# A change to a kernel

A Trainium2 kernel in Tile. Each change is traced through the code before it is run; then its result is given, and at the end why.

## The inputs

From the reference program:

~~~python
D_MODEL = 1024
BATCH = 1
SEQ = 1024
DEPTH = 1
DEC_BATCH = 8
DEC_SEQ = 1
PAST_LEN = 2048
PAGE_SIZE = 128
HEAD_DIM = 64
HEADS_PER_GROUP = 4
GROUPS = ((128, 1), (512, 4), (2048, 16))
N_GROUPS = len(GROUPS)
N_HEADS = HEADS_PER_GROUP * N_GROUPS
ATTN_WIDTH = N_HEADS * HEAD_DIM
ATTN_OUT_WIDTH = HEADS_PER_GROUP * HEAD_DIM
ROT_DIM = HEAD_DIM // 4
ROPE_THETA = 500000.0
C_CONV = D_MODEL
CONV_WIDTH = 31
D_FF = 2816
FFN_CONV_WIDTH = 3
EPS = 1e-6
NEG = -1e30
IN_WIDTH = 2 * C_CONV + 3 * ATTN_WIDTH + 2 * D_MODEL
SPLITS = (C_CONV, 2 * C_CONV, 2 * C_CONV + ATTN_WIDTH, 2 * C_CONV + 2 * ATTN_WIDTH,
          2 * C_CONV + 3 * ATTN_WIDTH, 2 * C_CONV + 3 * ATTN_WIDTH + D_MODEL)
kernel_name = 'hybrid_conformer_conv_dilated_swa_convffn_step'
_drawn_inputs = setup_inputs
def setup_inputs(seed: int = 0) -> dict:
    key = jax.random.key(seed)
    ks = iter(jax.random.split(key, 32))
    def nrm(shape, scale):
        return scale * jax.random.normal(next(ks), shape, jnp.float32)
    L = DEPTH
    w0, w1, w2 = GROUPS[0][0], GROUPS[1][0], GROUPS[2][0]
    kvs = lambda w: (L, DEC_BATCH, min(w, PAST_LEN), HEADS_PER_GROUP, HEAD_DIM)
    return {
        'x_prompt': nrm((BATCH, SEQ, D_MODEL), 1.0),
        'x_sample': nrm((DEC_BATCH, DEC_SEQ, D_MODEL), 1.0),
        'state_conv': nrm((L, DEC_BATCH, CONV_WIDTH - 1, C_CONV), 0.5),
        'cache_k_w128': nrm(kvs(w0), 1.0),
        'cache_v_w128': nrm(kvs(w0), 1.0),
        'cache_k_w512': nrm(kvs(w1), 1.0),
        'cache_v_w512': nrm(kvs(w1), 1.0),
        'cache_k_w2048': nrm(kvs(w2), 1.0),
        'cache_v_w2048': nrm(kvs(w2), 1.0),
        'state_ffn_conv': nrm((L, DEC_BATCH, FFN_CONV_WIDTH - 1, 2 * D_FF), 1.0),
        'g_mix': 1.0 + nrm((L, D_MODEL), 0.05),
        'w_in': nrm((L, D_MODEL, IN_WIDTH), D_MODEL ** -0.5),
        'w_dw': nrm((L, CONV_WIDTH, C_CONV), CONV_WIDTH ** -0.5),
        'b_dw': nrm((L, C_CONV), 0.02),
        'ln_g': 1.0 + nrm((L, C_CONV), 0.05),
        'ln_b': nrm((L, C_CONV), 0.02),
        'w_conv_out': nrm((L, C_CONV, D_MODEL), C_CONV ** -0.5),
        'w_attn_out': nrm((L, ATTN_OUT_WIDTH, D_MODEL), ATTN_OUT_WIDTH ** -0.5),
        'w_out': nrm((L, D_MODEL, D_MODEL), D_MODEL ** -0.5),
        'g_ffn': 1.0 + nrm((L, D_MODEL), 0.05),
        'w_up': nrm((L, D_MODEL, 2 * D_FF), D_MODEL ** -0.5),
        'w_fdw': nrm((L, FFN_CONV_WIDTH, 2 * D_FF), FFN_CONV_WIDTH ** -0.5),
        'b_fdw': nrm((L, 2 * D_FF), 0.02),
        'w_down': nrm((L, D_FF, D_MODEL), D_FF ** -0.5),
        'g_final': 1.0 + nrm((D_MODEL,), 0.05),
    }
def setup_inputs(seed=0):
    import zlib
    import numpy as np
    out = dict(_drawn_inputs(seed))
    spreads = {}
    factors = {'b_dw': 4.141, 'ln_g': 2.758, 'ln_b': 8.0, 'b_fdw': 4.031}
    for name, (base, spread) in spreads.items():
        noise = np.random.default_rng([zlib.crc32(name.encode()), seed]).standard_normal(out[name].shape)
        drawn = base * np.exp(spread * noise) if base else spread * noise
        out[name] = __import__('jax').numpy.asarray(drawn.astype(out[name].dtype))
    for name, factor in factors.items():
        out[name] = (out[name] * factor).astype(out[name].dtype)
    return out
~~~

## The kernel

This version passes the check below. Parts that the changes do not touch are left out, as marked.

~~~python
from collections import deque
from contextlib import ExitStack
import numpy as np
import concourse.bass as bass
import concourse.tile as tile
from concourse import mybir
from concourse._compat import with_exitstack
F32 = mybir.dt.float32
F32R = mybir.dt.float32r
AF = mybir.ActivationFunctionType
ALU = mybir.AluOpType
AX = mybir.AxisListType
P = 128
DM = 1024
SEQ = 1024
NS = 8
T = SEQ + NS
NC3 = 3
CW = T // NC3
KB = DM // P
DFF = 2816
NPAIR = DFF // P
EPS = 1e-6
NEG = -1e30
DILS = (1, 4, 16)
WINS = (128, 512, 2048)
SLOT = 1056
NSLOT = 31
WB = 3
PSA = {"mm": 4, "s": 2, "t": 1, "o": 1}
PSB = {"s": 1, "t": 1}
FB = 2
ZB = 2
GB = 4
LOW = 100000
EARLY = 300
GAPS = (2, 0, 3)
LAG = 1
PACE = 3
LD = 9
RATES = (4.5, 4, 4)
OMAJOR = 2
B_RATE = 1
TAPS = ((0, 512), (512, SEQ))
HALF = 64
OW = 2 * HALF + 4
CHUNKS = ((0, 2), (2, 6), (6, 10), (10, 14), (14, 18), (18, 22))
@with_exitstack
def trunk_step(ctx: ExitStack, tc: tile.TileContext, A: dict):
    nc = tc.nc
    PS = bass.MemoryType.PSUM
    DR = bass.MemoryType.DRAM
    const = ctx.enter_context(tc.tile_pool(name="const", bufs=1))
    wp = ctx.enter_context(tc.tile_pool(name="wp", bufs=2))
    blk = ctx.enter_context(tc.tile_pool(name="blk", bufs=NSLOT))
    small = ctx.enter_context(tc.tile_pool(name="small", bufs=2))
    dram = ctx.enter_context(tc.tile_pool(name="dram", bufs=1, space=DR))
    psb = [tc.alloc_tile_pool(name="psa", bufs=1, space=PS)]
    ph = [tc.alloc_tile_pool(name="ph0", bufs=2)]
    def scratch(name, tag, w=4 * P):
        return ph[0].tile([P, w], F32, tag=tag, name=name)
    def slot(name, dt=F32, w=T):
        return blk.tile([P, SLOT], dt, tag="blk", name=name)[:, :w]
    psn = [PSA]
    def bank(name, tag="mm"):
        return psb[0].tile([P, 512], F32, tag=tag, name=name, bufs=psn[0][tag])
    def wide(name):
        return psb[0].tile([P, NC3, 512], F32, tag="wide", name=name, bufs=2)
    def half_wide(name):
        return psb[0].tile([P, 512], F32, tag="wide", name=name, bufs=2)
    def v3(ap):
        return ap.rearrange("p (a b) -> p a b", a=NC3)
    later, second, taps = deque(), deque(), deque()
    def advance(queue):
        while queue:
            if callable(queue[0]):
                queue.popleft()()
                return
            try:
                next(queue[0])
                return
            except StopIteration:
                queue.popleft()
    def pump():
        for _ in range(1 + len(later) // LD):
            advance(later)
        for _ in range(B_RATE):
            advance(second)
        rate[1] += rate[0]
        while rate[1] >= 1:
            advance(taps)
            rate[1] -= 1
    rate = [0, 0]
    def drain():
        while later or second or taps:
            pump()
    def cs(c):
        return slice(c * CW, (c + 1) * CW)
    def load_const(name, shape):
        t = const.tile(list(shape), F32, name=f"c_{name}")
        nc.sync.dma_start(t, A[name])
        return t
    def low(n=LOW):
        return tc.high_priority(-n)
    cache_jobs = []
    n_weights = [0]
    anchor = [None]
    def after(first, then):
        if first is not None:
            tc.add_manual_dep(
                then.ins, first.ins.name,
                mybir.DependencyInfo(mybir.DependencyClass.NoSync, mybir.DependencyReason.DATA),
                reason="order",
            )
    def load_w(src, name):
        raw = wp.tile([P, 1024], F32, tag="raw", name=f"raw_{name}")
        d = nc.sync.dma_start(raw, src)
        hi = wp.tile([P, 1024], F32R, tag="hi", name=f"hi_{name}", bufs=WB)
        lo = wp.tile([P, 1024], F32R, tag="lo", name=f"lo_{name}", bufs=WB)
        with tc.high_priority(EARLY):
            nc.scalar.activation(hi, raw, AF.Copy)
            nc.vector.tensor_tensor(out=lo, in0=raw, in1=hi.bitcast(F32), op=ALU.subtract)
        n_weights[0] += 1
        if n_weights[0] % PACE == 0 and cache_jobs:
            dst, s = cache_jobs.pop(0)
            after(d, nc.sync.dma_start(dst, s))
        return hi, lo
    def product(ps, w, off, xh, xl, c, ks=None):
        n = len(xh)
        for k in ks or range(n):
            wh = w[0][:, (off + k) * P:(off + k + 1) * P]
            wl = w[1][:, (off + k) * P:(off + k + 1) * P]
            nc.tensor.matmul(ps[:, :CW], wh, xh[k][:, cs(c)], start=(k == 0), stop=False)
            nc.tensor.matmul(ps[:, :CW], wh, xl[k][:, cs(c)], start=False, stop=False)
            nc.tensor.matmul(ps[:, :CW], wl, xh[k][:, cs(c)], start=False, stop=(k == n - 1))
    def mm_blocks(jobs, xh, xl):
        for c in range(NC3):
            for w, off, name, evac in jobs:
                ps = bank(f"{name}_{c}")
                product(ps, w, off, xh, xl, c)
                evac(c, ps[:, :CW])
                pump()
    def mm_wide(jobs, xh, xl, order):
        tiles = [wide(name) for _, _, name, _ in jobs]
        for j, c in order:
            w, off, _, evac = jobs[j]
            product(tiles[j][:, c, :], w, off, xh, xl, c)
            if c == NC3 - 1:
                evac(tiles[j][:, :, :CW])
    ONE = ((0, 0), (0, 1), (0, 2))
    def split(src, hi, lo):
        nc.scalar.activation(hi, src, AF.Copy)
        nc.vector.tensor_tensor(out=lo, in0=src, in1=hi.bitcast(F32), op=ALU.subtract)
    mean_col = const.tile([P, 1], F32, name="mean_col")
    nc.vector.memset(mean_col, 1.0 / DM)
    eps_col = const.tile([P, 1], F32, name="eps_col")
    nc.vector.memset(eps_col, EPS)
    onesm = const.tile([P, P], F32, name="onesm")
    nc.vector.memset(onesm, 1.0)
    TOFF = (0, 128, 216)
    ALL = (0, 1, 2)
    def token_mean(s_tile, groups, name):
        ps = bank(f"tm_{name}", "t")
        j = 0
        for c in groups:
            for off in TOFF:
                o = c * CW + off
                nc.tensor.matmul(ps[:, j:j + 1], s_tile[:, o:o + P], mean_col, start=True, stop=True)
                j += 1
        return ps[:, :j]
    def rsqrt(ps, tmp):
        y, r, u = tmp
        nc.scalar.activation(y, ps, AF.Sqrt, bias=eps_col)
        nc.vector.reciprocal(r, y)
        nc.vector.scalar_tensor_tensor(u, r, -0.5, r, ALU.mult, ALU.mult)
        nc.vector.scalar_tensor_tensor(y, ps, EPS, u, ALU.add, ALU.mult)
        nc.vector.scalar_tensor_tensor(r, y, 1.5, r, ALU.add, ALU.mult)
        return r
    def token_rstd(ps, name):
        t = small.tile([P, 3, 9], F32, tag="rs", name=f"rs_{name}")
        return rsqrt(ps, [t[:, i, :ps.shape[-1]] for i in range(3)])
    def spread(r, name):
        d = scratch(f"diag_{name}", "sm", 3 * P).rearrange("p (a b) -> p a b", a=3)
        nc.vector.tensor_tensor(
            out=d,
            in0=ident.unsqueeze(1).broadcast_to([P, 3, P]),
            in1=r.unsqueeze(2).broadcast_to([P, 3, P]),
            op=ALU.mult,
        )
        ps = bank(f"sp_{name}", "s")
        for j, off in enumerate(TOFF):
            nc.tensor.matmul(ps[:, off:off + P], onesm, d[:, j, :], start=True, stop=True)
        return ps[:, :CW]
    def add_square(s, x, sl, first, name):
        n = sl.stop - sl.start
        if first:
            nc.scalar.activation(s[:, sl], x[:, sl], AF.Square)
            return
        if n == CW:
            q = scratch(f"sq_{name}", "pr", CW)
        else:
            q = scratch(f"sq_{name}", "ca", T)
        nc.scalar.activation(q, x[:, sl], AF.Square)
        nc.vector.tensor_tensor(out=s[:, sl], in0=s[:, sl], in1=q, op=ALU.add)
    def rms_apply(blocks, c, s, gi, outs_h, outs_l, name):
        rps = spread(token_rstd(token_mean(s, (c,), f"{name}{c}"), f"{name}{c}"), f"{name}{c}")
        rms_rows(blocks, c, rps, gi, outs_h, outs_l, name)
    def rms_rows(blocks, c, rps, gi, outs_h, outs_l, name):
        for k in range(KB):
            t = scratch(f"nrm_{name}{k}{c}", "pk", CW)
            nc.vector.scalar_tensor_tensor(t, blocks[k][:, cs(c)], pv[:, gi, k:k + 1], rps, ALU.mult, ALU.mult)
            split(t, outs_h[k][:, cs(c)], outs_l[k][:, cs(c)])
    x_in = A["xT"]
    w_in = A["w_in"]
    xs = [slot(f"x{k}") for k in range(KB)]
    def load_x(c):
        for k in range(KB):
            nc.sync.dma_start(xs[k][:, cs(c)], x_in[k][:, cs(c)])
    ident = load_const("ident", [P, P])
    pv = load_const("pvec", [P, 7, KB])
    warm = const.tile([P, 1], F32, name="warm")
    nc.scalar.activation(warm, mean_col, AF.Sqrt)
    G_MIX, G_FFN, G_FIN, B_DW, LN_G, LN_B = range(6)
    hh = [slot(f"hh{k}", F32R) for k in range(KB)]
    hl = [slot(f"hl{k}", F32R) for k in range(KB)]
    first_w, x_rows = [], []
    def load_rows(c):
        for off in TOFF:
            x_rows.append(slot(f"xrow{c}{off}", F32, DM))
            nc.sync.dma_start(x_rows[-1], A["x_rows"][c * CW + off:c * CW + off + P])
    def load_first(o, name):
        first_w.append(load_w(w_in[o], name))
    load_first(8, "ag0")
    load_x(0)
    load_first(0, "al0")
    load_first(9, "ag1")
    load_rows(0)
    load_x(1)
    load_rows(1)
    load_x(2)
    load_rows(2)
    x_sum = small.tile([P, 9], F32, tag="mu", name="x_sum")
    def scaled_split(c, g):
        for k in range(KB):
            xk = xs[k][:, cs(c)]
            nc.scalar.activation(hh[k][:, cs(c)], xk, AF.Copy, scale=pv[:, g, k:k + 1])
            nc.vector.scalar_tensor_tensor(hl[k][:, cs(c)], xk, pv[:, g, k:k + 1], hh[k][:, cs(c)].bitcast(F32),
                                           ALU.mult, ALU.subtract)
    def x_rstd(c):
        for i in range(3 * c, 3 * c + 3):
            sq = scratch(f"sq_n1{i}", "ca", T)
            nc.scalar.activation(sq[:, :DM], x_rows[i], AF.Square, scale=DM ** -0.5, accum_out=x_sum[:, i:i + 1])
        return spread(token_rstd(x_sum[:, 3 * c:3 * c + 3], f"n1{c}"), f"n1{c}")
    first_out = [slot("sg0"), slot("u0"), slot("sg1")]
    for c in range(NC3):
        scaled_split(c, G_MIX)
    for c in range(NC3):
        pss = []
        for i, w in enumerate(first_w):
            pss.append(bank(f"first{i}{c}"))
            product(pss[i], w, 0, hh, hl, c)
        rows = scratch(f"rows1{c}", "pr", CW)
        rps = x_rstd(c)
        nc.scalar.activation(rows, rps, AF.Copy)
        for t, ps in zip(first_out, pss):
            nc.vector.tensor_tensor(out=t[:, cs(c)], in0=ps[:, :CW], in1=rows, op=ALU.mult)
        rms_rows(xs, c, rps, G_MIX, hh, hl, "n1")
    wdw = load_const("w_dw", [P, KB, 31])
    wfd = load_const("w_fdw", [P, 2 * NPAIR, 3])
    bfd = load_const("b_fdw", [P, 2 * NPAIR])
    mask_b = load_const("mask_band", [P, 2 * P])
    mask_d = load_const("mask_diag", [P, P])
    sel = load_const("sel", [2 * NS, NS])
    hsum = const.tile([P, KB, NS], F32, name="hsum")
    def history():
        for i in range(2):
            t = slot(f"hist{i}", F32, 960).rearrange("p (k b t) -> p k b t", k=4, b=NS)
            nc.sync.dma_start(t, A["conv_hist"][:, i * 960:(i + 1) * 960].rearrange("p (k b t) -> p k b t", k=4, b=NS))
            yield
            for k in range(4):
                nc.vector.tensor_tensor(out=t[:, k], in0=t[:, k],
                                        in1=wdw[:, 4 * i + k, 0:30].unsqueeze(1).broadcast_to([P, NS, 30]), op=ALU.mult)
                if k % 2:
                    yield
            nc.vector.tensor_reduce(out=hsum[:, 4 * i:4 * i + 4, :], in_=t, op=ALU.add, axis=AX.X)
            yield
    def rows_copy(dst, src, b0, b1, lead, part=(0, 1)):
        s = src[b0:b1, lead:].rearrange("b (p f) -> p b f", p=P)
        d = dst[b0:b1].rearrange("b (p f) -> p b f", p=P)
        n = s.shape[-1] // part[1]
        f = slice(part[0] * n, (part[0] + 1) * n)
        return d[:, :, f], s[:, :, f]
    for w in WINS:
        step, parts = {128: (8, 1), 512: (2, 1), 2048: (1, 2)}[w]
        for kv in "kv":
            for b in range(0, NS, step):
                for part in range(parts):
                    cache_jobs.append(rows_copy(A[f"o_{kv}{w}"], A[f"cache_{kv}{w}"], b, b + step, 256, (part, parts)))
    cache_jobs.append(rows_copy(A["o_convs"], A["state_conv"], 0, NS, DM))
    cache_jobs.append(rows_copy(A["o_ffns"], A["state_ffn"], 0, NS, 2 * DFF))
    u_dram = [dram.tile([P, T], F32, name=f"u_dram{k}") for k in range(KB)]
    c_sum = scratch("c_sum", "ln", T)
    c_dram = [dram.tile([P, T], F32, name=f"c_dram{k}") for k in range(KB)]
    def in_jobs(*jobs):
        mm_blocks([(load_w(w_in[o], name), 0, name, ev) for o, name, ev in jobs], hh, hl)
    def glu(j, sg=None, u=None):
        sg = sg or slot(f"sg{j}")
        u = u or slot(f"u{j}")
        def ev_gate(c, ps):
            nc.scalar.activation(sg[:, cs(c)], ps, AF.Sigmoid)
        def ev_lin(c, ps):
            anchor[0] = nc.vector.tensor_tensor(out=u[:, cs(c)], in0=ps, in1=sg[:, cs(c)], op=ALU.mult)
        def store():
            nc.gpsimd.dma_start(u_dram[j], u)
            nc.gpsimd.dma_start(A["o_u"][j], u[:, SEQ - 30:T])
        return ev_gate, ev_lin, store
    def conv_wide(j):
        w = wdw[:, j, :]
        u = scratch(f"cu{j}", "cu", T)
        nc.gpsimd.dma_start(u, u_dram[j])
        acc = scratch(f"ca{j}", "ca", T)
        nc.gpsimd.tensor_scalar(acc[:, :SEQ], u[:, :SEQ], w[:, 30:31], pv[:, B_DW, j:j + 1], ALU.mult, ALU.add)
        yield
        for d in range(1, 31):
            for a, b in TAPS:
                lo_, hi_ = max(a, d), b
                after(anchor[0], nc.vector.scalar_tensor_tensor(
                    acc[:, lo_:hi_], u[:, lo_ - d:hi_ - d], w[:, 30 - d:31 - d], acc[:, lo_:hi_], ALU.mult, ALU.add))
                yield
        r = small.tile([P, NS], F32, tag="hr", name=f"hr{j}")
        nc.vector.scalar_tensor_tensor(r, u[:, SEQ:T], w[:, 30:31], hsum[:, j, :], ALU.mult, ALU.add)
        nc.vector.tensor_scalar(acc[:, SEQ:T], r, pv[:, B_DW, j:j + 1], None, ALU.add)
        if j == 0:
            nc.scalar.activation(c_sum, acc, AF.Copy)
        else:
            nc.vector.tensor_tensor(out=c_sum, in0=c_sum, in1=acc, op=ALU.add)
        nc.gpsimd.dma_start(c_dram[j], acc)
    glus = [glu(0, *first_out[:2]), glu(1, first_out[2])]
    for t in (first_out[0], first_out[2]):
        nc.scalar.activation(t, t, AF.Sigmoid)
    anchor[0] = nc.vector.tensor_tensor(out=first_out[1], in0=first_out[1], in1=first_out[0], op=ALU.mult)
    for j in range(KB):
        if j > 1:
            glus.append(glu(j))
            in_jobs((8 + j, f"ag{j}", glus[j][0]))
        if j > 0:
            in_jobs((j, f"al{j}", glus[j][1]))
        if j == 0:
            taps.append(history())
            rate[0] = RATES[0]
        glus[j][2]()
        taps.append(conv_wide(j))
        if j == 2:
            rope_c, rope_s = slot("rope_c"), slot("rope_s")
            nc.sync.dma_start(rope_c, A["rope"][0])
            nc.sync.dma_start(rope_s, A["rope"][1])
    def perm(ap, g):
        return ap[:, :SEQ].rearrange("p (m r) -> p r m", r=DILS[g])
    def major(ap, g):
        return ap[:, :SEQ].rearrange("p (r m) -> p r m", r=DILS[g])
    def rope(t, g, name):
# ... lines 362 to 365 left out
        if g == 0:
            nc.vector.tensor_tensor(out=t, in0=t, in1=p, op=ALU.add)
            return t
        r = slot(f"{name}r")
        if True:
            nc.vector.tensor_tensor(out=major(r, g), in0=perm(t, g), in1=perm(p, g), op=ALU.add)
            nc.vector.tensor_tensor(out=r[:, SEQ:T], in0=t[:, SEQ:T], in1=p[:, SEQ:T], op=ALU.add)
        return r
    def copy_to(t, scale):
        def ev(c, ps):
            nc.scalar.activation(t[:, cs(c)], ps, AF.Copy, scale=scale)
        return ev
    o_dram = [[dram.tile([SEQ, OW], F32, name=f"o_dram{g}{p}") for p in range(2)] for g in range(3)]
    ss_dram = [dram.tile([2 * NS, 3, P + 1], F32, name=f"ss_dram{p}") for p in range(2)]
    vn_dram = [dram.tile([NS, 3, P], F32, name=f"vn_dram{p}") for p in range(2)]
    def write_kv(t, g, p, kv):
        if g == 0:
            nc.gpsimd.dma_start(A[f"o_{kv}p128"][p], t[:, SEQ - P:SEQ])
        elif g == 1:
            nc.gpsimd.dma_start(A[f"o_{kv}p512"][p], t[:, :SEQ].rearrange("p (r m) -> p r m", r=4)[:, :, P:])
        else:
            nc.gpsimd.dma_start(A[f"o_{kv}p2048"][p], t[:, :SEQ])
        nc.gpsimd.dma_start(A[f"o_{kv}new"][2 * g + p], t[:, SEQ:T])
    def attention_unit(g, p):
# ... lines 390 to 405 left out
        def values():
            for half in range(2):
                ps = bank(f"vtr{b}{half}", "t")
                for i in range(4):
                    o = (half * 4 + i) * P
                    nc.tensor.transpose(ps[:, i * P:(i + 1) * P], vt[:, o:o + P], ident)
                nc.scalar.activation(v[:, half * 4:half * 4 + 4, :], ps.rearrange("p (i c) -> p i c", c=P), AF.Copy)
            ps = bank(f"vnt{b}", "t")
            nc.tensor.transpose(ps[:NS, :P], vt[:, SEQ:T], ident)
            vn = small.tile([NS, P], F32, tag="vn", name=f"vn{b}", bufs=1)
            nc.vector.tensor_copy(vn, ps[:NS, :P])
            nc.gpsimd.dma_start(vn_dram[p][:, g, :], vn)
        def keys(i):
            prev = (g == 0 and i > 0) or (g == 1 and i % 2 == 1)
            return (2 * P if prev else P), ((i - 1) * P if prev else i * P), prev
        probs, turned = {}, {}
        def scores(i):
            nk, k0, prev = keys(i)
            mask = mask_d if g == 2 else (mask_b if prev else mask_b[:, P:])
            sm = scratch(f"sm{b}{i}", "sm").rearrange("p (h k) -> p h k", h=2)
            mx = ot[:, i, 2 * HALF:2 * HALF + 2]
            den = ot[:, i, 2 * HALF + 2:2 * HALF + 4]
            for h in range(2):
                sps = bank(f"s{b}{i}{h}", "s")
                hs = slice(h * HALF, (h + 1) * HALF)
                nc.tensor.matmul(sps[:, :nk], q[hs, i * P:(i + 1) * P], k[hs, k0:k0 + nk], start=True, stop=True)
                nc.vector.tensor_tensor_reduce(
                    out=sm[:, h, :nk], in0=sps[:, :nk], in1=mask, scale=1.0, scalar=-3e38,
                    op0=ALU.add, op1=ALU.max, accum_out=mx[:, h:h + 1])
            nm = small.tile([P, 2], F32, tag="nm", name=f"nm{b}{i}")
            anchor[0] = nc.vector.tensor_scalar(nm, mx, -1.0, None, ALU.mult)
            probs[i] = scratch(f"pr{b}{i}", "pr").rearrange("p (h k) -> p h k", h=2)
            for h in range(2):
                nc.scalar.activation(probs[i][:, h, :nk], sm[:, h, :nk], AF.Exp, bias=nm[:, h:h + 1],
                                     accum_out=den[:, h:h + 1])
        def turn(i):
            nk = keys(i)[0]
            tps = bank(f"pt{b}{i}", "t")
            for h in range(2):
                for kb in range(nk // P):
                    o = h * nk + kb * P
                    nc.tensor.transpose(tps[:, o:o + P], probs[i][:, h, kb * P:(kb + 1) * P], ident)
            turned[i] = scratch(f"pk{b}{i}", "pk")
            nc.scalar.activation(turned[i][:, :2 * nk], tps[:, :2 * nk], AF.Copy)
        def weigh(i):
            nk, k0, _ = keys(i)
            ops = bank(f"o{b}{i}", "o")
            for h in range(2):
                for kb in range(nk // P):
                    o = h * nk + kb * P
                    nc.tensor.matmul(ops[:, h * HALF:(h + 1) * HALF], turned[i][:, o:o + P],
                                     v[:, k0 // P + kb, h * HALF:(h + 1) * HALF],
                                     start=(kb == 0), stop=(kb == nk // P - 1))
            nc.vector.tensor_copy(ot[:, i, :2 * HALF], ops[:, :2 * HALF])
        def step(t):
            if 0 <= t - 2:
                weigh(t - 2)
            if 0 <= t - 1 < 8:
                turn(t - 1)
            if t < 8:
                scores(t)
        def store():
            if g == 0:
                nc.gpsimd.dma_start(o_dram[g][p].rearrange("(i t) c -> t i c", t=P), ot)
            elif g == 1:
                nc.gpsimd.dma_start(
                    o_dram[g][p].rearrange("(b j r) c -> j r b c", j=P, r=4),
                    ot.rearrange("p (r b) c -> p r b c", b=2))
            else:
                dst = o_dram[g][p].rearrange("(m t a) c -> a m t c", m=HALF, a=2)
                for a in range(2):
                    nc.gpsimd.dma_start(dst[a], ot[a * HALF:(a + 1) * HALF])
        def sample_scores():
# ... lines 479 to 481 left out
            qb = small.tile([P, 2 * NS * (NS + 1)], F32, tag="qb", name=f"qb{b}", bufs=1)
# ... lines 483 to 487 left out
            def products():
                sps = bank(f"ss{b}", "o")
                for i in range(NS):
                    nc.tensor.matmul(sps[:2 * NS, :P + 1], qb[:, i * 2 * NS:(i + 1) * 2 * NS], kc[:, i, :],
                                     start=(i == 0), stop=(i == NS - 1))
                sc = small.tile([2 * NS, P + 1], F32, tag="sc", name=f"sc{b}", bufs=1)
                nc.vector.tensor_copy(sc, sps[:2 * NS, :P + 1])
                nc.gpsimd.dma_start(ss_dram[p][:, g, :], sc)
# ... lines 496 to 504 left out
    def combine(p):
# ... lines 506 to 520 left out
        st = small.tile([P, 8, 8, 2], F32, tag="cmb", name=f"cmb{p}", bufs=1)
# ... lines 522 to 524 left out
        after(anchor[0], nc.vector.tensor_tensor(out=m, in0=mxs[0], in1=mxs[1], op=ALU.max))
# ... lines 526 to 529 left out
        sst = small.tile([2 * NS, 4], F32, tag="sst", name=f"sst{p}")
        nc.vector.tensor_reduce(out=sst[:, 0:1], in_=ssp, op=ALU.max, axis=AX.XY, negate=True)
        nc.scalar.activation(ssp, ssp, AF.Exp, bias=sst[:, 0:1], accum_out=sst[:, 1:2])
# ... lines 533 to 550 left out
        dg = small.tile([2 * NS, 3, 2 * NS], F32, tag="sdg", name=f"sdg{p}")
# ... lines 552 to 567 left out
        ps = bank(f"spt{p}", "t")
        for g in range(3):
            nc.tensor.transpose(ps[:, g * 2 * NS:(g + 1) * 2 * NS], ssp[:, g, :P], ident[:2 * NS, :2 * NS])
        pT = small.tile([P, 3, 2 * NS], F32, tag="spT", name=f"spT{p}")
        nc.vector.tensor_copy(pT, ps[:, :6 * NS].rearrange("p (g c) -> p g c", g=3))
        yield
        ps = bank(f"sdd{p}", "t")
        nc.tensor.matmul(ps[:NS, :6 * NS], sel, dg.rearrange("p g c -> p (g c)"), start=True, stop=True)
        dd = small.tile([NS, 3, 2 * NS], F32, tag="sdd", name=f"sddt{p}")
        nc.vector.tensor_copy(dd, ps[:NS, :6 * NS].rearrange("p (g c) -> p g c", g=3))
        yield
        ps = bank(f"so{p}", "o")
# ... lines 580 to 586 left out
        so = small.tile([P, NS], F32, tag="so", name=f"sot{p}")
# ... lines 588 to 593 left out
    def layer_norm():
        mu = small.tile([P, 9], F32, tag="mu", name="mu")
# ... lines 596 to 630 left out
    sa_dram = [dram.tile([P, T], F32, name=f"sa_dram{k}") for k in range(KB)]
    mb_dram = [dram.tile([P, T], F32, name=f"mb_dram{k}") for k in range(KB)]
    sb_dram = [dram.tile([P, T], F32, name=f"sb_dram{k}") for k in range(KB)]
    last_sig = [None]
    def sig_to(t):
        def ev(c, ps):
            last_sig[0] = nc.scalar.activation(t[:, cs(c)], ps, AF.Sigmoid)
        return ev
    def times(t):
        def ev(c, ps):
            nc.vector.tensor_tensor(out=t[:, cs(c)], in0=ps, in1=t[:, cs(c)], op=ALU.mult)
        return ev
# ... lines 643 to 658 left out
    def swish(k):
        d = c_norm[k]
        after(last_sig[0], nc.scalar.activation(d, d, AF.Silu, scale=pv[:, LN_G, k:k + 1], bias=pv[:, LN_B, k:k + 1]))
        sh.append(slot(f"sh{k}", F32R))
        last_sig[0] = nc.scalar.activation(sh[k], d, AF.Copy)
    def rest(k):
        sl_.append(slot(f"sl{k}", F32R))
        nc.vector.tensor_tensor(out=sl_[k], in0=c_norm[k], in1=sh[k].bitcast(F32), op=ALU.subtract)
# ... lines 667 to 687 left out
    ph[0] = ctx.enter_context(tc.tile_pool(name="ph1", bufs=2))
# ... lines 689 to 696 left out
        def merge(sl, sa=sa, mb=mb, a=a, b=b):
            nc.vector.tensor_tensor(out=mb[:, sl], in0=mb[:, sl], in1=sa[:, sl], op=ALU.add)
            split(mb[:, sl], a[:, sl], b[:, sl])
        def gate(c, ps, ev=times(sa), merge=merge):
            ev(c, ps)
            merge(cs(c))
# ... lines 703 to 708 left out
    NO = 2 * NPAIR
# ... lines 710 to 722 left out
    psb[0] = ctx.enter_context(tc.tile_pool(name="psc", bufs=1, space=PS, reuse_waits="tile"))
    x1 = [slot(f"xr{j}") for j in range(KB)]
    def add_to(t):
        def ev(ps):
            nc.vector.tensor_tensor(out=v3(t), in0=ps, in1=v3(t), op=ALU.add)
        return ev
    s2 = slot("s2")
    def out_job(j):
        nc.sync.dma_start(x1[j], x_in[j])
        return load_w(A["w_out"][j], f"wo{j}"), 0, f"xo{j}", add_to(x1[j])
    END = range(KB - 3, KB)
# ... lines 734 to 737 left out
    last = [out_job(j) for j in END]
    h2h, h2l = mh, ml
    rows2 = slot("rows2")
    for c in range(NC3):
        ps = wide(f"xo_{c}")
# ... lines 743 to 751 left out
        r = token_rstd(token_mean(s2, (c,), f"n2{c}"), f"n2{c}")
        nc.scalar.activation(rows2[:, cs(c)], spread(r, f"n2{c}"), AF.Copy)
    def narrow_conv(o, z, name):
        acc = ph[0].tile([P, T], F32, tag="fa", name=f"{name}c", bufs=FB)
        nc.scalar.activation(acc, z, AF.Identity, scale=wfd[:, o, 2:3], bias=bfd[:, o:o + 1])
        for d, r in ((1, 1), (2, 0)):
            b = acc[:, d:SEQ]
            nc.vector.scalar_tensor_tensor(b, z[:, :SEQ - d], wfd[:, o, r:r + 1], b, ALU.mult, ALU.add)
        nc.vector.scalar_tensor_tensor(acc[:, SEQ:], z[:, SEQ:], wfd[:, o, 2:3], fpre[:, o, :], ALU.mult, ALU.add)
        nc.vector.tensor_copy(zt[:, o, :], z[:, SEQ - 2:])
        return acc
    def up_tile(name):
        return ph[0].tile([P, T], F32, tag="z", name=f"{name}z", bufs=ZB)
    def up_block(o, name):
        z = up_tile(name)
        def ev(ps):
            nc.vector.tensor_tensor(out=v3(z), in0=ps, in1=v3(rows2), op=ALU.mult)
        mm_wide([(load_w(A["w_up"][o], name), 0, name, ev)], h2h, h2l, ONE)
        return narrow_conv(o, z, name)
    gh, gl = [None] * NPAIR, [None] * NPAIR
    def gated(j, ga, va):
        nc.scalar.activation(ga, ga, AF.Silu)
        nc.vector.tensor_tensor(out=va, in0=va, in1=ga, op=ALU.mult)
        gh[j] = slot(f"gh{j}", F32R)
        gl[j] = ph[0].tile([P, T], F32R, tag="gl", name=f"gl{j}", bufs=GB) if GB > (j + 2) % 4 else slot(f"gl{j}", F32R)
        split(va, gh[j], gl[j])
    def up_first(blocks):
        ws = [load_w(A["w_up"][o], name) for o, name in blocks]
        zs = [slot(f"{name}z") for _, name in blocks]
        for c in range(NC3):
            ps = wide(f"up_{c}")
            for i in range(len(blocks)):
                product(ps[:, i, :], ws[i], 0, h2h, h2l, c)
                nc.vector.tensor_tensor(out=zs[i][:, cs(c)], in0=ps[:, i, :CW], in1=rows2[:, cs(c)], op=ALU.mult)
        return [lambda o=o, z=z, name=name: narrow_conv(o, z, name) for (o, name), z in zip(blocks, zs)]
    def up_pair(j, ga=None):
        if ga is None:
            ga = up_block(j, f"ug{j}")
        va = up_block(NPAIR + j, f"uv{j}")
        gated(j, ga, va)
    def down_jobs(ci):
        a, b = CHUNKS[ci]
        nk = b - a
        per = 8 // nk
        for oo in range(KB // per):
            base = a * DM + oo * 1024
            w = load_w(A["w_down"][:, base:base + 1024], f"wd{ci}{oo}")
            for o in range(oo * per, oo * per + per):
                yield w, (o % per) * nk, f"dn{ci}{o}", add_to(x1[o])
    def down(ci):
        a, b = CHUNKS[ci]
        for job in down_jobs(ci):
            mm_wide([job], gh[a:b], gl[a:b], ONE)
    first = up_first([(0, "ug0"), (NPAIR, "uv0"), (1, "ug1")])
    gated(0, first[0](), first[1]())
    up_pair(1, first[2]())
    for ci in range(1, len(CHUNKS)):
        a, b = CHUNKS[ci]
        up_pair(a)
# ... lines 811 to 815 left out
    a, b = CHUNKS[-1]
    jobs = list(down_jobs(len(CHUNKS) - 1))
    first, tiles = jobs[:2], [wide(f"dn_{i}") for i in range(2)]
    for ks in (range(b - a - 1), (b - a - 1,)):
        for i, (w, off, _, _) in enumerate(first):
            for c in ALL:
                product(tiles[i][:, c, :], w, off, gh[a:b], gl[a:b], c, ks)
    for o in range(OMAJOR):
        if o < 2:
            jobs[o][3](tiles[o][:, :, :CW])
        else:
            mm_wide([jobs[o]], gh[a:b], gl[a:b], ONE)
        for c in ALL:
            add_square(s3, x1[o], cs(c), o == 0, f"n3{o}{c}")
    for c in range(NC3):
        for o in range(OMAJOR, KB):
            ps = half_wide(f"dl{o}{c}")
            w, off, _, _ = jobs[o]
            product(ps, w, off, gh[a:b], gl[a:b], c)
            xk = x1[o][:, cs(c)]
            nc.vector.tensor_tensor(out=xk, in0=ps[:, :CW], in1=xk, op=ALU.add)
            add_square(s3, x1[o], cs(c), False, f"n3{o}{c}")
        rps = spread(token_rstd(token_mean(s3, (c,), f"n3{c}"), f"n3{c}"), f"n3{c}")
        for k in range(KB):
            xk = x1[k][:, cs(c)]
            nc.vector.scalar_tensor_tensor(xk, xk, pv[:, G_FIN, k:k + 1], rps, ALU.mult, ALU.mult)
            nc.sync.dma_start(A["o_y"][k][:, cs(c)], xk)
    for dst, s in cache_jobs:
        nc.sync.dma_start(dst, s)
_OUTS = {
    "o_y": (KB, P, T), "o_u": (KB, P, 30 + NS), "o_convs": (NS, 29 * DM),
    "o_kp128": (2, P, P), "o_vp128": (2, P, P),
    "o_kp512": (2, P, 4, P), "o_vp512": (2, P, 4, P),
    "o_kp2048": (2, P, SEQ), "o_vp2048": (2, P, SEQ),
    "o_knew": (6, P, NS), "o_vnew": (6, P, NS),
    "o_k128": (NS, 127 * 256), "o_v128": (NS, 127 * 256),
    "o_k512": (NS, 511 * 256), "o_v512": (NS, 511 * 256),
    "o_k2048": (NS, 2047 * 256), "o_v2048": (NS, 2047 * 256),
    "o_zt": (P, 2 * NPAIR, NS + 2), "o_ffns": (NS, 2 * DFF),
}
def _chan(v, n):
    return v.reshape(n, P).T
def _tiles(w):
    k, o = w.shape
    return w.reshape(k // P, P, o // P, P).transpose(2, 1, 0, 3).reshape(o // P, P, k)
def _constants():
    half = 8
    inv = np.float32(500000.0) ** (-np.arange(half, dtype=np.float32) / np.float32(half))
    pos = np.concatenate([np.arange(SEQ), np.full(NS, 2048)]).astype(np.float32)
    ang = (inv[:, None] * pos[None, :]).astype(np.float32)
    c = np.ones((P, T), np.float32)
    s = np.zeros((P, T), np.float32)
# ... lines 868 to 872 left out
    neg = np.float32(NEG)
    prev = np.where(i[None, :] >= i[:, None], np.float32(0), neg)
    own = np.where(i[None, :] <= i[:, None], np.float32(0), neg)
    diag = np.where((i[None, :] <= i[:, None]) & (i[None, :] // HALF == i[:, None] // HALF), np.float32(0), neg)
    sel = (np.arange(2 * NS)[:, None] // 2 == np.arange(NS)[None, :]).astype(np.float32)
    return {
        "rope": np.stack([c, s]), "mask_band": np.concatenate([prev, own], 1).astype(np.float32),
# ... lines 880 to 882 left out
def _layout(i):
    a = _constants()
    x = np.concatenate([i["x_prompt"][0], i["x_sample"][:, 0]], 0)
    a["x_rows"] = x
    a["xT"] = x.T.reshape(KB, P, T)
    a["pvec"] = np.stack([_chan(v, KB) for v in (
# ... lines 889 to 893 left out
    a["conv_hist"] = st.transpose(2, 0, 1).reshape(KB, P, NS * 30).transpose(1, 0, 2).reshape(P, KB * NS * 30)
    a["state_conv"] = st.reshape(NS, 30 * DM)
    sf = i["state_ffn_conv"][0]
    a["ffn_hist"] = sf.transpose(2, 1, 0).reshape(2 * NPAIR, P, 2 * NS).transpose(1, 0, 2).reshape(P, 2 * NPAIR * 2 * NS)
    a["state_ffn"] = sf.reshape(NS, 4 * DFF)
    a["w_in"] = _tiles(i["w_in"][0])
    a["w_conv_out"] = _tiles(i["w_conv_out"][0])
    a["w_out"] = _tiles(i["w_out"][0])
# ... lines 902 to 904 left out
    a["w_down"] = np.concatenate(
        [wd[s:e].transpose(1, 2, 0, 3).reshape(P, (e - s) * DM) for s, e in CHUNKS], 1)
    kT, vC = [], []
    for w, d in zip(WINS, DILS):
        k = i[f"cache_k_w{w}"][0]
        v = i[f"cache_v_w{w}"][0]
        a[f"cache_k{w}"] = k.reshape(NS, w * 256)
        a[f"cache_v{w}"] = v.reshape(NS, w * 256)
        ks = k[:, ::d].reshape(NS, P, 2, P)
        kT.append(ks.transpose(2, 3, 0, 1).reshape(2, P, NS * P))
        vC.append(v[:, ::d].reshape(NS, P, 2, P).transpose(2, 0, 1, 3))
    a["kT"] = np.concatenate(kT, 0)
    a["vC"] = np.concatenate(vC, 0)
    return {k: np.ascontiguousarray(v) for k, v in a.items()}
def _results(r):
    y = r["o_y"].reshape(DM, T).T
    out = [y[None, :SEQ], y[SEQ:, None]]
    u = r["o_u"].reshape(DM, 30 + NS).T
    out.append(u[None, None, :30])
    out.append(np.concatenate([r["o_convs"].reshape(NS, 29, DM), u[30:, None]], 1)[None])
    for g, w in enumerate(WINS):
        prm, smp = [], []
        for kv in "kv":
# ... lines 928 to 930 left out
            t = t.reshape(2 * P, d, n // d).transpose(2, 1, 0).reshape(n, 4, 64)
            prm.append(t[None, None])
            new = r[f"o_{kv}new"][2 * g:2 * g + 2].reshape(2 * P, NS).T.reshape(NS, 1, 4, 64)
            smp.append(np.concatenate([r[f"o_{kv}{w}"].reshape(NS, w - 1, 4, 64), new], 1)[None])
        out += prm + smp
    z = r["o_zt"].transpose(1, 0, 2).reshape(2 * DFF, NS + 2).T
    out.append(z[None, None, :2])
    out.append(np.stack([r["o_ffns"].reshape(NS, 2 * DFF), z[2:]], 1)[None])
    return tuple(np.ascontiguousarray(o) for o in out)
def kernel(**inputs):
# ... lines 941 to 944 left out
    args = {}
    for name, a in arrays.items():
        args[name] = nc.dram_tensor(name, a.shape, mybir.dt.from_np(a.dtype), kind="ExternalInput").ap()
    for name, shape in _OUTS.items():
        args[name] = nc.dram_tensor(name, shape, F32, kind="ExternalOutput").ap()
# ... lines 950 to 954 left out
~~~

## The check

Each version is built for the chip and then run in the instruction-level simulator with its race detector on. The run must end, and the outputs must be finite and agree with the reference within bounds. A version can fail by a data race, a semaphore race, a deadlock, NaN or inf, wrong values, a read of memory that it has not written, or a refusal by the build. The simulator fills memory that was never written with NaN and refuses most reads of bytes that still belong to an earlier tile. Tile gives a tile its slot at its first write; tiles of one tag take their slots in the order in which the code first writes them, while other ready work may be reordered; a deadlock over slots is found when the kernel is built.

## Change 1, to the kernel above

~~~diff
--- before.py
+++ after.py
@@ -45,6 +45,18 @@
 HALF = 64
 OW = 2 * HALF + 4
 CHUNKS = ((0, 2), (2, 6), (6, 10), (10, 14), (14, 18), (18, 22))
+class Queue:
+    def __init__(self, engine, tie):
+        self.engine, self.tie, self.held, self.last = engine, tie, False, None
+    def __getattr__(self, name):
+        op = getattr(self.engine, name)
+        def issue(*args, **kwargs):
+            ins = op(*args, **kwargs)
+            if self.held:
+                self.tie(self.last, ins)
+                self.last = ins
+            return ins
+        return issue
 @with_exitstack
 def trunk_step(ctx: ExitStack, tc: tile.TileContext, A: dict):
     nc = tc.nc
@@ -112,19 +124,28 @@
                 mybir.DependencyInfo(mybir.DependencyClass.NoSync, mybir.DependencyReason.DATA),
                 reason="order",
             )
-    def load_w(src, name):
+    act, dve = Queue(nc.scalar, after), Queue(nc.vector, after)
+    def hold(on):
+        act.held = dve.held = on
+        act.last = dve.last = None
+    def fetch_w(src, name):
         raw = wp.tile([P, 1024], F32, tag="raw", name=f"raw_{name}")
-        d = nc.sync.dma_start(raw, src)
+        return raw, nc.sync.dma_start(raw, src)
+    def split_w(raw, name):
         hi = wp.tile([P, 1024], F32R, tag="hi", name=f"hi_{name}", bufs=WB)
         lo = wp.tile([P, 1024], F32R, tag="lo", name=f"lo_{name}", bufs=WB)
         with tc.high_priority(EARLY):
-            nc.scalar.activation(hi, raw, AF.Copy)
-            nc.vector.tensor_tensor(out=lo, in0=raw, in1=hi.bitcast(F32), op=ALU.subtract)
+            act.activation(hi, raw, AF.Copy)
+            dve.tensor_tensor(out=lo, in0=raw, in1=hi.bitcast(F32), op=ALU.subtract)
+        return hi, lo
+    def load_w(src, name):
+        raw, d = fetch_w(src, name)
+        w = split_w(raw, name)
         n_weights[0] += 1
         if n_weights[0] % PACE == 0 and cache_jobs:
             dst, s = cache_jobs.pop(0)
             after(d, nc.sync.dma_start(dst, s))
-        return hi, lo
+        return w
     def product(ps, w, off, xh, xl, c, ks=None):
         n = len(xh)
         for k in ks or range(n):
@@ -132,7 +153,8 @@
             wl = w[1][:, (off + k) * P:(off + k + 1) * P]
             nc.tensor.matmul(ps[:, :CW], wh, xh[k][:, cs(c)], start=(k == 0), stop=False)
             nc.tensor.matmul(ps[:, :CW], wh, xl[k][:, cs(c)], start=False, stop=False)
-            nc.tensor.matmul(ps[:, :CW], wl, xh[k][:, cs(c)], start=False, stop=(k == n - 1))
+            last_mm = nc.tensor.matmul(ps[:, :CW], wl, xh[k][:, cs(c)], start=False, stop=(k == n - 1))
+        return last_mm
     def mm_blocks(jobs, xh, xl):
         for c in range(NC3):
             for w, off, name, evac in jobs:
@@ -149,8 +171,8 @@
                 evac(tiles[j][:, :, :CW])
     ONE = ((0, 0), (0, 1), (0, 2))
     def split(src, hi, lo):
-        nc.scalar.activation(hi, src, AF.Copy)
-        nc.vector.tensor_tensor(out=lo, in0=src, in1=hi.bitcast(F32), op=ALU.subtract)
+        act.activation(hi, src, AF.Copy)
+        dve.tensor_tensor(out=lo, in0=src, in1=hi.bitcast(F32), op=ALU.subtract)
     mean_col = const.tile([P, 1], F32, name="mean_col")
     nc.vector.memset(mean_col, 1.0 / DM)
     eps_col = const.tile([P, 1], F32, name="eps_col")
@@ -170,18 +192,18 @@
         return ps[:, :j]
     def rsqrt(ps, tmp):
         y, r, u = tmp
-        nc.scalar.activation(y, ps, AF.Sqrt, bias=eps_col)
-        nc.vector.reciprocal(r, y)
-        nc.vector.scalar_tensor_tensor(u, r, -0.5, r, ALU.mult, ALU.mult)
-        nc.vector.scalar_tensor_tensor(y, ps, EPS, u, ALU.add, ALU.mult)
-        nc.vector.scalar_tensor_tensor(r, y, 1.5, r, ALU.add, ALU.mult)
+        act.activation(y, ps, AF.Sqrt, bias=eps_col)
+        dve.reciprocal(r, y)
+        dve.scalar_tensor_tensor(u, r, -0.5, r, ALU.mult, ALU.mult)
+        dve.scalar_tensor_tensor(y, ps, EPS, u, ALU.add, ALU.mult)
+        dve.scalar_tensor_tensor(r, y, 1.5, r, ALU.add, ALU.mult)
         return r
     def token_rstd(ps, name):
         t = small.tile([P, 3, 9], F32, tag="rs", name=f"rs_{name}")
         return rsqrt(ps, [t[:, i, :ps.shape[-1]] for i in range(3)])
-    def spread(r, name):
+    def spread(r, name, behind=None):
         d = scratch(f"diag_{name}", "sm", 3 * P).rearrange("p (a b) -> p a b", a=3)
-        nc.vector.tensor_tensor(
+        dve.tensor_tensor(
             out=d,
             in0=ident.unsqueeze(1).broadcast_to([P, 3, P]),
             in1=r.unsqueeze(2).broadcast_to([P, 3, P]),
@@ -189,7 +211,7 @@
         )
         ps = bank(f"sp_{name}", "s")
         for j, off in enumerate(TOFF):
-            nc.tensor.matmul(ps[:, off:off + P], onesm, d[:, j, :], start=True, stop=True)
+            after(behind, nc.tensor.matmul(ps[:, off:off + P], onesm, d[:, j, :], start=True, stop=True))
         return ps[:, :CW]
     def add_square(s, x, sl, first, name):
         n = sl.stop - sl.start
@@ -205,10 +227,10 @@
     def rms_apply(blocks, c, s, gi, outs_h, outs_l, name):
         rps = spread(token_rstd(token_mean(s, (c,), f"{name}{c}"), f"{name}{c}"), f"{name}{c}")
         rms_rows(blocks, c, rps, gi, outs_h, outs_l, name)
-    def rms_rows(blocks, c, rps, gi, outs_h, outs_l, name):
-        for k in range(KB):
+    def rms_rows(blocks, c, rps, gi, outs_h, outs_l, name, ks=range(KB)):
+        for k in ks:
             t = scratch(f"nrm_{name}{k}{c}", "pk", CW)
-            nc.vector.scalar_tensor_tensor(t, blocks[k][:, cs(c)], pv[:, gi, k:k + 1], rps, ALU.mult, ALU.mult)
+            dve.scalar_tensor_tensor(t, blocks[k][:, cs(c)], pv[:, gi, k:k + 1], rps, ALU.mult, ALU.mult)
             split(t, outs_h[k][:, cs(c)], outs_l[k][:, cs(c)])
     x_in = A["xT"]
     w_in = A["w_in"]
@@ -229,7 +251,7 @@
             x_rows.append(slot(f"xrow{c}{off}", F32, DM))
             nc.sync.dma_start(x_rows[-1], A["x_rows"][c * CW + off:c * CW + off + P])
     def load_first(o, name):
-        first_w.append(load_w(w_in[o], name))
+        first_w.append(fetch_w(w_in[o], name)[0])
     load_first(8, "ag0")
     load_x(0)
     load_first(0, "al0")
@@ -243,28 +265,49 @@
     def scaled_split(c, g):
         for k in range(KB):
             xk = xs[k][:, cs(c)]
-            nc.scalar.activation(hh[k][:, cs(c)], xk, AF.Copy, scale=pv[:, g, k:k + 1])
-            nc.vector.scalar_tensor_tensor(hl[k][:, cs(c)], xk, pv[:, g, k:k + 1], hh[k][:, cs(c)].bitcast(F32),
-                                           ALU.mult, ALU.subtract)
-    def x_rstd(c):
+            act.activation(hh[k][:, cs(c)], xk, AF.Copy, scale=pv[:, g, k:k + 1])
+            dve.scalar_tensor_tensor(hl[k][:, cs(c)], xk, pv[:, g, k:k + 1], hh[k][:, cs(c)].bitcast(F32),
+                                     ALU.mult, ALU.subtract)
+    first_out = [slot("sg0"), slot("u0"), slot("sg1")]
+    first_ps = {}
+    def first_products(c):
+        for i, w in enumerate(ws):
+            first_ps[c, i] = bank(f"first{i}{c}")
+            first_ps[c] = product(first_ps[c, i], w, 0, hh, hl, c)
+    def first_rows(c):
         for i in range(3 * c, 3 * c + 3):
             sq = scratch(f"sq_n1{i}", "ca", T)
-            nc.scalar.activation(sq[:, :DM], x_rows[i], AF.Square, scale=DM ** -0.5, accum_out=x_sum[:, i:i + 1])
-        return spread(token_rstd(x_sum[:, 3 * c:3 * c + 3], f"n1{c}"), f"n1{c}")
-    first_out = [slot("sg0"), slot("u0"), slot("sg1")]
-    for c in range(NC3):
-        scaled_split(c, G_MIX)
-    for c in range(NC3):
-        pss = []
-        for i, w in enumerate(first_w):
-            pss.append(bank(f"first{i}{c}"))
-            product(pss[i], w, 0, hh, hl, c)
-        rows = scratch(f"rows1{c}", "pr", CW)
-        rps = x_rstd(c)
-        nc.scalar.activation(rows, rps, AF.Copy)
-        for t, ps in zip(first_out, pss):
-            nc.vector.tensor_tensor(out=t[:, cs(c)], in0=ps[:, :CW], in1=rows, op=ALU.mult)
-        rms_rows(xs, c, rps, G_MIX, hh, hl, "n1")
+            act.activation(sq[:, :DM], x_rows[i], AF.Square, scale=DM ** -0.5, accum_out=x_sum[:, i:i + 1])
+        rps = spread(token_rstd(x_sum[:, 3 * c:3 * c + 3], f"n1{c}"), f"n1{c}", first_ps[c])
+        rows = slot(f"rows1{c}", F32, CW)
+        act.activation(rows, rps, AF.Copy)
+        return rows
+    def first_evac(c, rows):
+        for i, t in enumerate(first_out):
+            dve.tensor_tensor(out=t[:, cs(c)], in0=first_ps[c, i][:, :CW], in1=rows, op=ALU.mult)
+    def rescale(c, rows, ks=range(KB)):
+        rms_rows(xs, c, rows, G_MIX, hh, hl, "n1", ks)
+    hold(True)
+    ws = [split_w(first_w[0], "ag0")]
+    scaled_split(0, G_MIX)
+    ws += [split_w(first_w[1], "al0"), split_w(first_w[2], "ag1")]
+    first_products(0)
+    rows0 = first_rows(0)
+    scaled_split(1, G_MIX)
+    first_evac(0, rows0)
+    first_products(1)
+    rescale(0, rows0, range(4))
+    rows1 = first_rows(1)
+    scaled_split(2, G_MIX)
+    first_evac(1, rows1)
+    first_products(2)
+    rescale(0, rows0, range(4, KB))
+    rescale(1, rows1, range(4))
+    rows2 = first_rows(2)
+    first_evac(2, rows2)
+    rescale(1, rows1, range(4, KB))
+    rescale(2, rows2)
+    hold(False)
     wdw = load_const("w_dw", [P, KB, 31])
     wfd = load_const("w_fdw", [P, 2 * NPAIR, 3])
     bfd = load_const("b_fdw", [P, 2 * NPAIR])
~~~

### Trace

1. Hunks in order.
- New class `Queue`: wraps an engine. While `held`, it ties each instruction it issues to the previous one through `after`.
- `act`, `dve`, `hold`: one wrapper for ScalarE, one for VectorE. `load_w` is cut into `fetch_w` (tag "raw", 2 buffers) and `split_w` (tags "hi" and "lo", 3 buffers each).
- `product` now returns its last matmul.
- `split`, `rsqrt`, `spread`, `rms_rows` issue through `act`/`dve`. `spread` gains `behind`, which orders its matmuls after a product, and `rms_rows` gains `ks`.
- `load_first` only fetches. Its splits move to after all the loads.
- The first stage becomes a hand-ordered sequence under `hold(True)`. `rows1{c}` moves from scratch "pr" to a "blk" slot.

2. The wrapper. `__getattr__` is reached only for names missing on the object. `engine`, `tie`, `held` and `last` are set in `__init__`, so there is no recursion. With `last` None, `after` skips because of `if first is not None`. Earlier code already passes results of `nc.vector` and `nc.scalar` calls to `after` and uses `.ins`. The matmul result is used the same way now, and the printed code shows nothing against that.

What does a tie do? It is a NoSync edge from each held instruction to the next on the same engine. So from `hold(True)` to `hold(False)`, ScalarE and VectorE each follow code order exactly. PE and the DMA queues stay free, apart from the `behind` edges.

3. With code order fixed, any tile that waits for a slot must not have that slot's last reader tied behind the tile's own first write. Each tag is tested against that.

Tag "raw", 2 buffers: ag0, al0, ag1 are fetched before any split. The third load needs raw ag0 released, that is, its ACT copy and DVE subtract done. `split_w(first_w[0], "ag0")` is the first held instruction on both engines and needs only the first load. The third load then proceeds, and al0 and ag1 are split after `scaled_split(0)`. There is no cycle here.

Tags "hi" and "lo": three tiles in three buffers, so nothing waits.

4. PSUM tag "mm", 4 banks. `first_products(0)` takes 3 and `first_products(1)` takes the fourth, then needs two more. `first_evac(0, rows0)` precedes it and reads the three old banks. `rows0` needs only `spread`, which is ordered behind the last product of c=0, and that product is itself before. Tag "s": one bank per c out of 2, read by `act.activation(rows, rps, AF.Copy)` in the same call. Neither closes a cycle.

5. Tag "blk", `NSLOT = 31`. Which tiles hold slots, in order of first write?
- `load_x(0)` first writes xs0 to xs7: 8 slots. `load_x(1)` and `load_x(2)` write the same tiles.
- `load_rows(0)`, `load_rows(1)`, `load_rows(2)` each make three `slot(f"xrow{c}{off}", F32, DM)` tiles, written by DMA at once: 9 slots, 17 in all.
- `scaled_split(0, G_MIX)` first writes hh[k] on ACT and hl[k] on DVE, alternating: hh0, hl0, hh1, hl1, and so on, 16 tiles.
- `first_out` and `rows1{c}` are written only later.

So xs and the rows take 17, leaving 31 - 17 = 14. Trip k=0 takes slots 18 and 19. Trip k=3 takes 24 and 25. Trip k=6 takes 30 and 31. Trip k=7 needs numbers 32 and 33. The total is 33 against 31, so hh7 must wait for a release.

6. Which of the 31 can be released before hh7 is written?
- xs: read later by `scaled_split(1)`, `scaled_split(2)` and by `rescale`, the last being `rescale(2, rows2)`. Held.
- hh0 to hh6 and hl0 to hl6: read by the products and rewritten by `rescale`. Held.
- xrow tiles: their sole reader is `act.activation(sq[:, :DM], x_rows[i], AF.Square, ...)` in `first_rows`. The first of these, i=0, is in `first_rows(0)`.

So the only possible donor is an xrow tile, freed by a Square.

7. Where is that Square in the ACT chain? The chain reads: copy for hi ag0, hh0 to hh7 of c=0, copies for hi al0 and hi ag1, then Squares 0, 1, 2. Square 0 is thus tied behind the write of hh7. The write of hh7 waits for a slot that only a Square can free, and the Square waits for hh7 through the ties. That is a cycle.

Does the earlier version break on the same 33? There `scaled_split` and `x_rstd` used plain `nc.scalar` without ties. The Squares depend only on the row loads, x_sum and two "ca" buffers, which each Square itself finishes. They were free to run ahead of hh7 on ACT, releasing xrow slots. So 33 against 31 was harmless there, and it was the freedom to reorder that made it so. The ties remove it.

8. Could the DMA row tiles take their slots later than hh and hl, so that ScalarE goes on with 8 + 16 = 24? Tiles of one tag are first written in code order, and `load_rows(2)` is called before `hold(True)`. hh0 therefore follows all nine row tiles. `load_rows(2)` itself needs only the 17th slot, so nothing defers it past hh. The escape does not exist. The priority `EARLY` covers only the weight splits and cannot override an edge.

9. Remaining places. The name `rows2` is bound to a tile in the first stage and rebound by `rows2 = slot("rows2")` before the FFN closures run. `ws` in `up_first` is local. `rms_rows` receives SBUF rows in place of a PSUM operand, legal on VectorE. The three `rows1{c}` slots come after hh7 and add further demand, but are not reached. `_layout` is partly left out and has no bearing on the count.

10. Weighing. The slot cycle is certain on every schedule, since it rests on the count 33 against 31, the first-write order and the ACT ties. It is met when the schedule is built, before any value is computed. Values and races elsewhere show no fault. The forecast is that the build will find a deadlock over the "blk" slots at hh7.

Verdict before the run: it deadlocks (chance of passing: 4 in 100).

### Result

The version deadlocked.

~~~text
DeadlockException: Deadlock detected!
Tile qb1_3038 (needed by I-3039, InstMemset from kernel.py::526) is waiting for a slot of tag 'qb' of pool 'small' (bufs=1); all of that tag's slots are held by qb0_2487.
Tile raw_al1_649 (needed by I-650, InstDMACopy from kernel.py::133) is waiting for a slot of tag 'raw' of pool 'wp' (bufs=2); all of that tag's slots are held by raw_ag1_123, raw_al0_121.
Tile hh7_102 (needed by I-181, InstActivation from kernel.py::54) is waiting for a slot of tag 'blk' of pool 'blk' (bufs=31); all of that tag's slots are held by hh0_95, hh1_96, hh2_97, hh3_98, hh4_99, hh5_100, hh6_101, hl0_103, hl1_104, hl2_105, hl3_106, hl4_107, hl5_108, hl6_109, x0_81, x1_82, x2_83, x3_84, x4_85, x5_86, x6_87, x7_88, xrow00_125, xrow0128_127, xrow0216_129, xrow10_139, xrow1128_141, xrow1216_143, xrow20_153, xrow2128_155, xrow2216_157.
If the tiles on a line above must be live at the same time, raise bufs= for their tag or give some of them another tag.
  line 993, in kernel: with tile.TileContext(nc, schedule_with_timeline_sim=True) as tc:
~~~

## Trying a fix

Steps 5 to 7 found it: hh7_102 at I-181 is that tile, and its 31 holders include the nine xrow tiles. raw_al1_649 is downstream, since raw_al0 and raw_ag1 await copies tied behind hh7. The Squares must be free of the ACT ties, for `first_evac(0, rows0)` too.

~~~diff
--- before.py
+++ after.py
@@ -278,5 +278,5 @@
         for i in range(3 * c, 3 * c + 3):
             sq = scratch(f"sq_n1{i}", "ca", T)
-            act.activation(sq[:, :DM], x_rows[i], AF.Square, scale=DM ** -0.5, accum_out=x_sum[:, i:i + 1])
+            nc.scalar.activation(sq[:, :DM], x_rows[i], AF.Square, scale=DM ** -0.5, accum_out=x_sum[:, i:i + 1])
         rps = spread(token_rstd(x_sum[:, 3 * c:3 * c + 3], f"n1{c}"), f"n1{c}", first_ps[c])
         rows = slot(f"rows1{c}", F32, CW)
~~~

Untied Squares need only row loads and the two recycled "ca" buffers, so all nine xrow slots can drain before hh7. Demand is 17 + 16 + 3 for first_out + 3 for rows1 = 39, less 9 released = 30 against 31. No tile or buffer is added, and every other tie remains. The qb line may hide a later fault, and NoSync ties between data-dependent neighbours are untested; both weigh less than the closed count. Chance of passing: 82 in 100.

The patched version passed the check.

The pass confirms the cure: the nine Squares can free their row slots before hh7, and the qb line hid no later fault. The patched version was not run on a chip. Given up is the Squares' fixed place in ScalarE's order; the other ties stay. "The Squares must be free of the ACT ties" is too strong: tied Squares placed before `scaled_split(0, G_MIX)` would also free the slots.

## Why change 1 failed

The rule comes from the section on the check and from the message: tiles of one tag take slots in the order of their first writes, and a full tag makes the next writer wait for a release. A tie that puts the releasing instruction behind that writer closes a cycle. The kernel before the change had the same 33 tiles, but its plain `nc.scalar` Squares could run before hh7.

On a chip. The build stops while the instructions are being ordered, so no program exists and nothing reaches a chip.

On a chip. The build stops while the instructions are being ordered, so no program exists and nothing reaches a chip.

The trace in hindsight. The forecast was right, and by the real cause. Steps 5 to 7 decided it. The pass of the patched version bears them out, since untying the Squares alone removed the deadlock.

One claim is false. Step 3 says "Each tag is tested against that"; the steps test raw, hi, lo, mm, s and blk, but never "sm", "pk" or "rs", and step 7 looks at "ca" only for the earlier version. The outcome does not depend on these.

The first result settles step 2's open point: the build accepted the matmul's result, and the wrapper's, in `after` and reached slot ordering. No deciding step rested on left-out lines.

To carry over. When a change chains an engine's instructions in code order, count each tag's live tiles at every first write; where the count exceeds `bufs`, check that the instructions that free the slots needed do not themselves wait for that write, whether through the chain, another engine's chain or the data.
